# A change to a kernel

A Trainium2 kernel in Tile. Each change is traced through the code before it is run; then its result is given, and at the end why.

## The inputs

From the reference program:

~~~python
D_MODEL = 1024
BATCH = 1
SEQ = 128
DEPTH = 1
DEC_BATCH = 1
DEC_SEQ = 1024
PAST_LEN = 256
GRID_W = 64
EPS = 1e-6
A_HEADS = 4
A_HEAD_DIM = 128
A_WIDTH = A_HEADS * A_HEAD_DIM
CHUNK = 128
MLA_HEADS = 4
QK_NOPE = 128
QK_ROPE = 64
V_HEAD = 128
B_WIDTH = MLA_HEADS * V_HEAD
Q_RANK = 256
KV_RANK = 128
AXIS_PAIRS = QK_ROPE // 4
ROPE_THETA = 10000.0
Q_BLOCK = 128
ATTN_SCALE = 1.0 / math.sqrt(QK_NOPE + QK_ROPE)
IN_WIDTHS = (A_WIDTH, A_WIDTH, A_WIDTH, Q_RANK, KV_RANK, QK_ROPE, B_WIDTH)
IN_WIDTH = 3 * A_WIDTH + Q_RANK + KV_RANK + QK_ROPE + B_WIDTH
MIX_WIDTH = A_WIDTH + B_WIDTH
kernel_name = 'hymba_chunkmlp_mla_diffusion_step'
_drawn_inputs = setup_inputs
def setup_inputs(seed: int = 0) -> dict:
    key = jax.random.key(seed)
    ks = jax.random.split(key, 20)
    def nrm(k, shape, scale=1.0):
        return jax.random.normal(k, shape, jnp.float32) * scale
    return {
        'x_prompt': nrm(ks[0], (BATCH, SEQ, D_MODEL)),
        'x_sample': nrm(ks[1], (DEC_BATCH, DEC_SEQ, D_MODEL)),
        'cache_ckv': nrm(ks[2], (DEC_BATCH, DEPTH, PAST_LEN, KV_RANK)),
        'cache_krope': nrm(ks[3], (DEC_BATCH, DEPTH, PAST_LEN, QK_ROPE)),
        'c': nrm(ks[4], (DEC_BATCH, D_MODEL)),
        'c_ctx': nrm(ks[5], (D_MODEL,)),
        'norm_g': 1.0 + nrm(ks[6], (DEPTH, D_MODEL), 0.02),
        'w_ada': nrm(ks[7], (DEPTH, D_MODEL, 3 * D_MODEL), D_MODEL ** -0.5),
        'b_ada': nrm(ks[8], (DEPTH, 3 * D_MODEL), 0.01),
        'w_in': nrm(ks[9], (DEPTH, D_MODEL, IN_WIDTH), D_MODEL ** -0.5),
        'w_s': nrm(ks[10], (DEPTH, A_HEADS, CHUNK, CHUNK), CHUNK ** -0.5),
        'b_s': nrm(ks[11], (DEPTH, A_HEADS, CHUNK), 0.02),
        'g_v': 1.0 + nrm(ks[12], (DEPTH, A_HEADS, A_HEAD_DIM), 0.02),
        'q_norm_g': 1.0 + nrm(ks[13], (DEPTH, Q_RANK), 0.02),
        'w_uq': nrm(ks[14], (DEPTH, Q_RANK, MLA_HEADS * (QK_NOPE + QK_ROPE)), Q_RANK ** -0.5),
        'kv_norm_g': 1.0 + nrm(ks[15], (DEPTH, KV_RANK), 0.02),
        'w_ukv': nrm(ks[16], (DEPTH, KV_RANK, MLA_HEADS * (QK_NOPE + V_HEAD)), KV_RANK ** -0.5),
        'w_o': nrm(ks[17], (DEPTH, MIX_WIDTH, D_MODEL), MIX_WIDTH ** -0.5),
        'final_g': 1.0 + nrm(ks[18], (D_MODEL,), 0.02),
    }
def setup_inputs(seed=0):
    import zlib
    import numpy as np
    out = dict(_drawn_inputs(seed))
    spreads = {}
    factors = {'cache_ckv': 7.759,
     'cache_krope': 8.0,
     'norm_g': 3.154,
     'b_ada': 5.478,
     'b_s': 65.832,
     'g_v': 73.047,
     'q_norm_g': 23.493,
     'kv_norm_g': 22.283,
     'final_g': 23.186}
    for name, (base, spread) in spreads.items():
        noise = np.random.default_rng([zlib.crc32(name.encode()), seed]).standard_normal(out[name].shape)
        drawn = base * np.exp(spread * noise) if base else spread * noise
        out[name] = __import__('jax').numpy.asarray(drawn.astype(out[name].dtype))
    for name, factor in factors.items():
        out[name] = (out[name] * factor).astype(out[name].dtype)
    return out
~~~

## The kernel

This version passes the check below.

~~~python
import math
from contextlib import ExitStack
import concourse.bass as bass
import concourse.tile as tile
from concourse import mybir
from concourse.masks import make_identity
from concourse._compat import with_exitstack
F32 = mybir.dt.float32
F32R = mybir.dt.float32r
BF16 = mybir.dt.bfloat16
I32 = mybir.dt.int32
AF = mybir.ActivationFunctionType
ALU = mybir.AluOpType
AX = mybir.AxisListType
PSUM = bass.MemoryType.PSUM
P = 128
NT = 9
NS = 8
NK = 8
GW = 3 * P
EPS = 1e-6
ATTN_SCALE = 1.0 / math.sqrt(192.0)
CTX0 = 9 * P
def f32(ap):
    return ap.bitcast(F32)
@with_exitstack
def tile_hymba_step(ctx: ExitStack, tc: tile.TileContext, I, O):
    nc = tc.nc
    V, S, G, T = nc.vector, nc.scalar, nc.gpsimd, nc.tensor
    def opened(name, bufs=1, space=None, side=None):
        kw = dict(name=name, bufs=bufs, reuse_waits="tile")
        if space is not None:
            kw["space"] = space
        if side is not None:
            kw["side"] = side
        cm = tc.tile_pool(**kw)
        return cm, cm.__enter__()
    def closed(cm):
        cm.__exit__(None, None, None)
    def lo_of(lo, src, hi):
        V.tensor_tensor(lo, src, f32(hi), op=ALU.subtract)
    def pool_copy(out, in_):
        G.tensor_scalar(out, in_, 1.0, 0.0, op0=ALU.mult, op1=ALU.add)
    def rsqrt(pool, v, n, tag):
        r = pool.tile([P, n], F32, tag=f"{tag}r", name=f"{tag}r")
        t = pool.tile([P, n], F32, tag=f"{tag}t", name=f"{tag}t")
        w = pool.tile([P, n], F32, tag=f"{tag}w", name=f"{tag}w")
        V.tensor_scalar(t.bitcast(I32), v.bitcast(I32), 1, None, op0=ALU.logical_shift_right)
        V.tensor_scalar(r.bitcast(I32), t.bitcast(I32), -1, 0x5F3759DF, op0=ALU.mult, op1=ALU.add)
        V.tensor_scalar(w, v, -0.5, None, op0=ALU.mult)
        for _ in range(3):
            V.tensor_tensor(t, r, r, op=ALU.mult)
            V.tensor_tensor(t, t, w, op=ALU.mult)
            V.scalar_tensor_tensor(r, t, 1.5, r, op0=ALU.add, op1=ALU.mult)
        return r
    def mean_eps(pool, ssq, n, width, tag):
        v = pool.tile([P, n], F32, tag=f"{tag}v", name=f"{tag}v")
        V.tensor_scalar(v, ssq, 1.0 / width, EPS, op0=ALU.mult, op1=ALU.add)
        return v
    def passes3(ps, terms):
        n = len(terms)
        for j, (wh, wl, xh, xl) in enumerate(terms):
            T.matmul(ps, wh, xh, start=j == 0, stop=False)
            T.matmul(ps, wh, xl, start=False, stop=False)
            T.matmul(ps, wl, xh, start=False, stop=j == n - 1)
    c_pc, pc = opened("pc", side="right")
    c_mx, mx = opened("mx", side="right")
    c_mc, mc = opened("mc", side="right")
    c_sm, sm = opened("sm", bufs=2, side="right")
    c_pt, pst = opened("pst", bufs=2, space=PSUM)
    c_pa, psa = opened("psa", bufs=6, space=PSUM)
    ident = pc.tile([P, P], F32, tag="ident", name="ident")
    make_identity(nc, ident)
    ones = pc.tile([P, P], F32, tag="ones", name="ones")
    V.memset(ones, 1.0)
    cst = pc.tile([P, 64], F32, tag="cst", name="cst")
    nc.sync.dma_start(cst, I["cst"])
    condT = cst[:, 0:16].rearrange("p (c k) -> p c k", c=2)
    normg = cst[:, 16:24]
    badaT = cst[:, 24:48].rearrange("p (k j) -> p k j", j=3)
    gvT = cst[:, 48:52]
    qgT = cst[:, 52:54]
    cs = pc.tile([P, 2, 8], F32, tag="cs", name="cs")
    S.activation(cs, condT, AF.Silu)
    at = pc.tile([P, 8, 2, 2], F32, tag="at", name="at")
    gateT = pc.tile([P, 2, 8], F32, tag="gateT", name="gateT")
    scl = pc.tile([P, NT], F32, tag="scl", name="scl")
    nscl = pc.tile([P, NT], F32, tag="nscl", name="nscl")
    mixA = mx.tile([P, 4, NT * P], F32, tag="mixA", name="mixA")
    c_ht, ht = opened("ht", side="left")
    c_w1, w1 = opened("w1", side="left")
    c_va, va = opened("va", side="left")
    c_vb, vb = opened("vb", side="left")
    def slot(i, name, shape, dt=F32):
        return (va if i < 8 else vb).tile([P] + shape, dt, tag=f"S{i}", name=name)
    hh, hl = {}, {}
    for k in range(NK):
        for g in range(3):
            hh[k, g] = ht.tile([P, GW], F32R, tag=f"hh{k}{g}", name=f"hh{k}{g}")
            hl[k, g] = ht.tile([P, GW], F32R, tag=f"hl{k}{g}", name=f"hl{k}{g}")
    wvr, xt = {}, {}
    wvh, wvl, wqh, wql = {}, {}, {}, {}
    def load_wv(k):
        wvr[k] = w1.tile([P, 512], F32, tag="wr", name=f"wvr{k}", bufs=2)
        nc.sync.dma_start(wvr[k], I["w_v"][k])
    def load_x(t, i):
        xt[t] = slot(i, f"x{t}", [1024])
        nc.sync.dma_start(xt[t], I["x"][t])
    def normalise(ts_, on_dve):
        n = len(ts_)
        ssq = vb.tile([P, 3], F32, tag="ssq", name=f"ssq{ts_[0]}", bufs=2)
        for j, t in enumerate(ts_):
            junk = vb.tile([P, 1024], BF16, tag="junk", name=f"junk{t}")
            S.activation(junk, xt[t], AF.Square, accum_out=ssq[:, j : j + 1])
        v = mean_eps(vb, ssq[:, :n], n, 1024.0, f"x{n}")
        r = rsqrt(vb, v, n, f"x{n}")
        for j, t in enumerate(ts_):
            if on_dve:
                V.tensor_scalar(xt[t], xt[t], r[:, j : j + 1], None, op0=ALU.mult)
            else:
                S.activation(xt[t], xt[t], AF.Copy, scale=r[:, j : j + 1])
    def split_w1(k, raw, n, pre):
        h_ = w1.tile([P, n], F32R, tag=f"wh{k}", name=f"{pre}h{k}")
        l_ = w1.tile([P, n], F32R, tag=f"wl{k}", name=f"{pre}l{k}")
        pool_copy(h_, raw)
        G.tensor_tensor(l_, raw, f32(h_), op=ALU.subtract)
        return h_, l_
    def matvec(acc, chunk, cond, k0=0):
        if k0 == 0:
            V.tensor_scalar(acc, chunk[0], cs[:, cond, 0:1], None, op0=ALU.mult)
        for kk in range(0 if k0 else 1, len(chunk)):
            V.scalar_tensor_tensor(acc, chunk[kk], cs[:, cond, k0 + kk : k0 + kk + 1], acc, op0=ALU.mult, op1=ALU.add)
    def load_ada(k, cond, slots):
        out = []
        for hf_ in range(2):
            ch = slot(slots[hf_], f"ada{k}{cond}{hf_}", [4, 256])
            nc.sync.dma_start(ch, I["ada_ss"][k][:, hf_ * 4 : hf_ * 4 + 4, :])
            out += [ch[:, i, :] for i in range(4)]
        return out
    def acc_tile(name):
        return va.tile([P, 256], F32, tag="acc", name=name, bufs=2)
    def mod_sum(k, cond, acc, ps):
        T.matmul(ps[:, 0:1], acc[:, 0:128], ones[:, 0:1], start=True, stop=True)
        T.matmul(ps[:, 1:2], acc[:, 128:256], ones[:, 0:1], start=True, stop=True)
        md = va.tile([P, 2], F32, tag="md", name=f"md{k}{cond}", bufs=2)
        V.tensor_tensor(md, ps, badaT[:, k, 0:2], op=ALU.add)
        V.scalar_tensor_tensor(at[:, k, cond, 1:2], md[:, 1:2], 1.0, normg[:, k : k + 1], op0=ALU.add, op1=ALU.mult)
        V.tensor_copy(at[:, k, cond, 0:1], md[:, 0:1])
    def transposes(k, ts_, ps):
        for j, t in enumerate(ts_):
            T.transpose(ps[:, j * P : (j + 1) * P], xt[t][:, k * P : (k + 1) * P], ident)
    def modulate(k, g, c0, c1, ps, cond):
        w = c1 - c0
        hf = va.tile([P, GW], F32, tag="hf", name=f"hf{k}{g}{c0}", bufs=3)
        S.activation(hh[k, g][:, c0:c1], ps, AF.Identity, bias=at[:, k, cond, 0:1], scale=at[:, k, cond, 1:2])
        S.activation(hf[:, :w], ps, AF.Identity, bias=at[:, k, cond, 0:1], scale=at[:, k, cond, 1:2])
        lo_of(hl[k, g][:, c0:c1], hf[:, :w], hh[k, g][:, c0:c1])
    def v_terms(k, t, acc):
        g, j = t // 3, t % 3
        sl = slice(j * P, (j + 1) * P)
        a, b = hh[k, g][:, sl], hl[k, g][:, sl]
        T.matmul(acc, a, wvh[k], start=k == 0, stop=False)
        T.matmul(acc, a, wvl[k], start=False, stop=False)
        T.matmul(acc, b, wvh[k], start=False, stop=k == NK - 1)
    ada, accs = {}, {}
    def prep(k):
        if k + 1 < NK:
            ada[k + 1] = load_ada(k + 1, 0, ADA[(k + 1) % 3])
            load_wv(k + 1)
        accs[k] = acc_tile(f"acc{k}0")
        matvec(accs[k], ada[k], 0)
        wvh[k], wvl[k] = split_w1(k, wvr[k], 512, "v")
    def stage_h(k, g):
        ts_ = [3 * g, 3 * g + 1, 3 * g + 2][: 3 if g < 2 else 2]
        w = len(ts_) * P
        ps = pst.tile([P, 512], F32, tag="t", name=f"xT{k}{g}")
        transposes(k, ts_, ps)
        if g == 0:
            mod_sum(k, 0, accs[k], ps[:, 384:386])
        modulate(k, g, 0, w, ps[:, :w], 0)
    ADA = ((0, 1), (2, 3), (4, 5))
    for t in (0, 1, 2):
        load_x(t, 6 + t)
    ada[0] = load_ada(0, 0, ADA[0])
    load_wv(0)
    for t in (3, 4, 5):
        load_x(t, 6 + t)
    normalise([0, 1, 2], True)
    normalise([3, 4, 5], False)
    wsT = vb.tile([P, 4, P], F32, tag="wsT", name="wsT")
    bsb = vb.tile([P, 4, P], F32, tag="bsb", name="bsb")
    kvg = mc.tile([P, P], F32, tag="kvg", name="kvg")
    w2raw, w2hi, w2lo = {}, {}, {}
    def load_w2(i):
        w2raw[i] = slot(4 + i % 2, f"w2r{i}", [8, P])
        nc.sync.dma_start(w2raw[i], I["w_t"][i])
    def split_w2(i):
        a, b = ((0, 1), (2, 3), (6, 7))[i % 3]
        w2hi[i] = slot(a, f"w2h{i}", [8, P], F32R)
        w2lo[i] = slot(b, f"w2l{i}", [8, P], F32R)
        pool_copy(w2hi[i], w2raw[i])
        lo_of(w2lo[i], w2raw[i], w2hi[i])
    RING = ((8, 9), (6, 7), (8, 9), (6, 7), (8, 9), (11, 8), (9, 11), (8, 9))
    cada = {}
    def ctx_load(k):
        cada[k] = load_ada(k, 1, RING[k])
    def ctx_sum(k):
        acc = acc_tile(f"acc{k}1")
        matvec(acc, cada[k], 1)
        def fin():
            ps = psa.tile([P, 512], F32, tag="acc", name=f"cps{k}")
            mod_sum(k, 1, acc, ps[:, 0:2])
        return fin
    vacc = {}
    for t in range(6):
        vacc[t] = psa.tile([P, 512], F32, tag="acc", name=f"vacc{t}")
    for k in range(NK + 1):
        if k < NK:
            prep(k)
            stage_h(k, 0)
            stage_h(k, 1)
        if k == 7:
            load_x(6, 10)
            load_x(7, 11)
            nc.sync.dma_start(wsT, I["wsT"])
            nc.sync.dma_start(bsb, I["b_s"].broadcast_to([P, 512]))
            nc.sync.dma_start(kvg, I["kv_g"].broadcast_to([P, P]))
            normalise([6, 7], False)
            ctx_load(0)
            ctx_load(1)
            load_w2(0)
            load_w2(1)
        if k > 0:
            for t in range(6):
                v_terms(k - 1, t, vacc[t])
    gv = {}
    def v_post(ts_):
        n = len(ts_)
        ssv = vb.tile([P, 3, 4], F32, tag="ssv", name=f"ssv{ts_[0]}", bufs=2)
        for j, t in enumerate(ts_):
            gv[t] = vb.tile([P, 4, P], F32, tag="gv", name=f"gv{t}", bufs=3)
            S.activation(gv[t], vacc[t].rearrange("p (h d) -> p h d", h=4), AF.Gelu_apprx_tanh)
            sq = vb.tile([P, 4, P], F32, tag="junk", name=f"sq{t}")
            G.tensor_tensor(sq, gv[t], gv[t], op=ALU.mult)
            V.tensor_reduce(ssv[:, j, :], sq, axis=AX.X, op=ALU.add)
        flat = ssv[:, :n, :].rearrange("p t h -> p (t h)")
        v = mean_eps(vb, flat, 4 * n, float(P), f"vv{n}")
        r = rsqrt(vb, v, 4 * n, f"vv{n}")
        for j, t in enumerate(ts_):
            rb = r[:, 4 * j : 4 * j + 4].unsqueeze(2).broadcast_to([P, 4, P])
            G.tensor_tensor(gv[t], gv[t], rb, op=ALU.mult)
    def chunk_mix(t):
        ps = pst.tile([P, 512], F32, tag="t", name=f"mixp{t}")
        for h in range(4):
            T.matmul(ps[:, h * P : (h + 1) * P], gv[t][:, h, :], wsT[:, h, :], start=True, stop=True)
        for h in range(4):
            V.scalar_tensor_tensor(
                mixA[:, h, t * P : (t + 1) * P], ps[:, h * P : (h + 1) * P], gvT[:, h : h + 1], bsb[:, h, :],
                op0=ALU.mult, op1=ALU.add,
            )
    stage_h(0, 2)
    v_post([0, 1, 2])
    for t in (6, 7):
        vacc[t] = psa.tile([P, 512], F32, tag="acc", name=f"vacc{t}")
    csum = {}
    for k in range(1, NK + 1):
        if k < NK:
            stage_h(k, 2)
        for t in (6, 7):
            v_terms(k - 1, t, vacc[t])
        if k == 2:
            split_w2(0)
        if k == 3:
            csum[0] = ctx_sum(0)
            ctx_load(2)
        if k == 4:
            for t in (0, 1, 2):
                chunk_mix(t)
            v_post([3, 4, 5])
        if k == 5:
            csum[0]()
            split_w2(1)
            load_w2(2)
        if k == 6:
            csum[1] = ctx_sum(1)
            ctx_load(3)
    load_x(8, 10)
    def channels(i, g, between=None):
        blk, h = divmod(i, 4)
        ps = psa.tile([P, 512], F32, tag="acc", name=f"tp{i}{g}")
        passes3(ps[:, :GW], [(w2hi[i][:, k, :], w2lo[i][:, k, :], hh[k, g], hl[k, g]) for k in range(NK)])
        gc = slice(g * GW, (g + 1) * GW)
        if blk == 2:
            S.activation(mixB[:, h, gc], ps[:, :GW], AF.Silu)
        else:
            tmp = va.tile([P, GW], F32, tag="hf", name=f"tmp{i}{g}", bufs=3)
            S.activation(tmp, ps[:, :GW], AF.Gelu_apprx_tanh if blk == 0 else AF.Silu)
            if between is not None:
                between()
            G.tensor_tensor(mixA[:, h, gc], mixA[:, h, gc], tmp, op=ALU.mult)
    def ctx_h(k):
        ps = pst.tile([P, 512], F32, tag="t", name=f"xT8{k}")
        transposes(k, [8], ps)
        modulate(k, 2, 2 * P, 3 * P, ps[:, :P], 1)
    v_post([6, 7])
    normalise([8], False)
    for n, (i, g) in enumerate(((0, 0), (0, 1), (1, 0), (1, 1), (2, 0), (2, 1))):
        k = n + 2
        csum[k] = ctx_sum(k)
        if k + 2 < NK:
            ctx_load(k + 2)
        channels(i, g)
        csum[k - 1]()
        if n == 0:
            for t in (3, 4, 5):
                chunk_mix(t)
        if n == 1:
            for t in (6, 7):
                chunk_mix(t)
        if n == 2:
            split_w2(2)
            load_w2(3)
        if n >= 2:
            ctx_h(n - 2)
            if n >= 4:
                ctx_h(n - 0)
    csum[7]()
    ctx_h(2)
    ctx_h(3)
    ctx_h(6)
    ctx_h(7)
    load_w2(4)
    vacc[8] = psa.tile([P, 512], F32, tag="acc", name="vacc8")
    for k in range(NK):
        v_terms(k, 8, vacc[8])
    v_post([8])
    channels(0, 2, between=lambda: chunk_mix(8))
    split_w2(3)
    channels(1, 2)
    split_w2(4)
    channels(2, 2)
    closed(c_vb)
    c_mb, mb = opened("mb", side="right")
    mixB = mb.tile([P, 4, NT * P], F32, tag="mixB", name="mixB")
    c_vg, vg = opened("vg", side="left")
    def gate_sums(j):
        out = [acc_tile(f"accg{j}{cond}") for cond in range(2)]
        for hf_ in range(2):
            ch = vg.tile([P, 4, 256], F32, tag="ada", name=f"adag{j}{hf_}", bufs=2)
            nc.sync.dma_start(ch, I["ada_g"][j][:, 4 * hf_ : 4 * hf_ + 4, :])
            for cond in range(2):
                matvec(out[cond], [ch[:, i, :] for i in range(4)], cond, 4 * hf_)
        return out
    def gate_cols(j, accs_):
        ps = pst.tile([P, 512], F32, tag="t", name=f"gps{j}")
        for cond in range(2):
            for i in range(2):
                c0 = 2 * cond + i
                T.matmul(ps[:, c0 : c0 + 1], accs_[cond][:, i * P : (i + 1) * P], ones[:, 0:1], start=True, stop=True)
        for cond in range(2):
            V.tensor_tensor(gateT[:, cond, 2 * j : 2 * j + 2], ps[:, 2 * cond : 2 * cond + 2], badaT[:, 2 * j : 2 * j + 2, 2], op=ALU.add)
    for i in range(3, 12):
        if i + 2 < 12:
            load_w2(i + 2)
        gs = gate_sums(i - 4) if 4 <= i < 8 else None
        for g in range(3):
            channels(i, g)
            if g == 0 and i + 2 < 12:
                split_w2(i + 2)
        if gs is not None:
            gate_cols(i - 4, gs)
        if i >= 4:
            k = i - 4
            raw = w1.tile([P, 512], F32, tag="wr", name=f"wqr{k}", bufs=2)
            nc.sync.dma_start(raw[:, :448], I["w_q"][k])
            wqh[k], wql[k] = split_w1(k, raw[:, :448], 448, "q")
    closed(c_vg)
    closed(c_va)
    c_zp, zp = opened("zp", side="right")
    zt = {}
    cqh = zp.tile([P, 2, NT * P], F32R, tag="cqh", name="cqh")
    cql = zp.tile([P, 2, NT * P], F32R, tag="cql", name="cql")
    wfh = zp.tile([P, 2, 4, P], F32R, tag="wfh", name="wfh")
    wfl = zp.tile([P, 2, 4, P], F32R, tag="wfl", name="wfl")
    wrh = zp.tile([P, 2, 256], F32R, tag="wrh", name="wrh")
    wrl = zp.tile([P, 2, 256], F32R, tag="wrl", name="wrl")
    rope = zp.tile([P, 2, NS, 64], F32, tag="rope", name="rope")
    nc.sync.dma_start(rope, I["rope"])
    wuv = pc.tile([P, 4, P], F32, tag="wuv", name="wuv")
    nc.sync.dma_start(wuv, I["w_uv"])
    def fold(h):
        raw = w1.tile([P, 512], F32, tag="wr", name=f"fr{h}", bufs=2)
        nc.sync.dma_start(raw[:, :384], I["w_qk"][h])
        ps = pst.tile([P, 512], F32, tag="t", name=f"fold{h}")
        for q in range(2):
            T.matmul(ps[:, q * P : (q + 1) * P], raw[:, q * P : (q + 1) * P], raw[:, 256:384], start=True, stop=True)
        for q in range(2):
            src = ps[:, q * P : (q + 1) * P]
            S.activation(wfh[:, q, h, :], src, AF.Copy, scale=qgT[:, q : q + 1])
            V.scalar_tensor_tensor(wfl[:, q, h, :], src, qgT[:, q : q + 1], f32(wfh[:, q, h, :]), op0=ALU.mult, op1=ALU.subtract)
    for h in range(4):
        fold(h)
    rraw = w1.tile([P, 512], F32, tag="wr", name="rraw", bufs=2)
    nc.sync.dma_start(rraw, I["w_uqr"])
    for q in range(2):
        src = rraw[:, q * 256 : (q + 1) * 256]
        S.activation(wrh[:, q, :], src, AF.Copy, scale=qgT[:, q : q + 1])
        V.scalar_tensor_tensor(wrl[:, q, :], src, qgT[:, q : q + 1], f32(wrh[:, q, :]), op0=ALU.mult, op1=ALU.subtract)
    kvn = zp.tile([P, NT, P], F32, tag="kvn", name="kvn")
    krd = zp.tile([P, NT, 2, 64], F32, tag="krd", name="krd")
    def z_stats(t, ps):
        zt[t] = zp.tile([P, 448], F32, tag="z", name=f"z{t}", bufs=2)
        zs = zt[t]
        ssz = sm.tile([P, 2], F32, tag="ssz", name=f"ssz{t}")
        j1 = sm.tile([P, 256], BF16, tag="j1", name=f"j1{t}", bufs=1)
        S.activation(j1, ps[:, 0:256], AF.Square, accum_out=ssz[:, 0:1])
        S.activation(j1[:, :128], ps[:, 256:384], AF.Square, accum_out=ssz[:, 1:2])
        S.copy(zs, ps[:, :448])
        v = sm.tile([P, 2], F32, tag="zv", name=f"zv{t}")
        V.tensor_scalar(v[:, 0:1], ssz[:, 0:1], 1.0 / 256.0, EPS, op0=ALU.mult, op1=ALU.add)
        V.tensor_scalar(v[:, 1:2], ssz[:, 1:2], 1.0 / 128.0, EPS, op0=ALU.mult, op1=ALU.add)
        r = rsqrt(sm, v, 2, "z")
        V.tensor_scalar(scl[:, t : t + 1], r[:, 0:1], ATTN_SCALE, None, op0=ALU.mult)
        V.tensor_scalar(nscl[:, t : t + 1], r[:, 0:1], -ATTN_SCALE, None, op0=ALU.mult)
        V.scalar_tensor_tensor(kvn[:, t, :], zs[:, 256:384], r[:, 1:2], kvg, op0=ALU.mult, op1=ALU.mult)
        kr = zs[:, 384:448]
        if t < NS:
            t1 = sm.tile([P, 64], F32, tag="kr1", name=f"kr1{t}")
            t2 = sm.tile([P, 64], F32, tag="kr2", name=f"kr2{t}")
            G.tensor_tensor(t1, kr, rope[:, 0, t, :], op=ALU.mult)
            G.tensor_tensor(t2[:, 0:32], kr[:, 32:64], rope[:, 1, t, 0:32], op=ALU.mult)
            G.tensor_tensor(t2[:, 32:64], kr[:, 0:32], rope[:, 1, t, 32:64], op=ALU.mult)
            G.tensor_tensor(krd[:, t, 0, :], t1, t2, op=ALU.add)
            G.tensor_tensor(krd[:, t, 1, :], t1, t2, op=ALU.add)
        else:
            G.tensor_copy(krd[:, t, 0, :], kr)
            G.tensor_copy(krd[:, t, 1, :], kr)
            nc.sync.dma_start(O["new_ckv"], kvn[:, t, :])
            nc.sync.dma_start(O["new_krope"], kr)
    def cq_transpose(t):
        ps = pst.tile([P, 512], F32, tag="t", name=f"cqT{t}")
        for q in range(2):
            T.transpose(ps[:, q * P : (q + 1) * P], zt[t][:, q * P : (q + 1) * P], ident)
        src = ps[:, 0:256].rearrange("p (q c) -> p q c", q=2)
        dh = cqh[:, :, t * P : (t + 1) * P]
        S.copy(dh, src)
        lo_of(cql[:, :, t * P : (t + 1) * P], src, dh)
    for t in range(NT):
        g, j = t // 3, t % 3
        sl = slice(j * P, (j + 1) * P)
        ps = psa.tile([P, 512], F32, tag="acc", name=f"zacc{t}")
        for k in range(NK):
            a, b = hh[k, g][:, sl], hl[k, g][:, sl]
            T.matmul(ps[:, :448], a, wqh[k], start=k == 0, stop=False)
            T.matmul(ps[:, :448], a, wql[k], start=False, stop=False)
            T.matmul(ps[:, :448], b, wqh[k], start=False, stop=k == NK - 1)
        z_stats(t, ps)
        if t > 0:
            cq_transpose(t - 1)
    cq_transpose(NT - 1)
    closed(c_w1)
    closed(c_ht)
    c_kv, kv = opened("kv", side="left")
    c_q2, qp2 = opened("q2", side="left")
    c_q1, qp1 = opened("q1", side="left")
    c_q0, qp0 = opened("q0", side="left")
    qpool = {0: qp0, 1: qp1, 2: qp2}
    kch = kv.tile([P, 11 * P], F32R, tag="kch", name="kch")
    kcl = kv.tile([P, 11 * P], F32R, tag="kcl", name="kcl")
    krh = kv.tile([P, 11 * P], F32R, tag="krh", name="krh")
    krl = kv.tile([P, 11 * P], F32R, tag="krl", name="krl")
    vh = kv.tile([P, 11, P], F32R, tag="vh", name="vh")
    vl = kv.tile([P, 11, P], F32R, tag="vl", name="vl")
    qnh, qnl, qr = {}, {}, {}
    def q_alloc(g):
        pl = qpool[g]
        nr = 3 if g < 2 else 2
        qnh[g] = pl.tile([P, 4, GW], F32R, tag="qnh", name=f"qnh{g}")
        qnl[g] = pl.tile([P, 4, GW], F32R, tag="qnl", name=f"qnl{g}")
        qr[g] = (pl.tile([P, 4, nr * P], F32R, tag="qrr", name=f"qrr{g}"), pl.tile([P, 4, GW], F32R, tag="qru", name=f"qru{g}"))
    def q_nope(g, h):
        ps = psa.tile([P, 512], F32, tag="acc", name=f"qn{g}{h}")
        gc = slice(g * GW, (g + 1) * GW)
        passes3(ps[:, :GW], [(wfh[:, q, h, :], wfl[:, q, h, :], cqh[:, q, gc], cql[:, q, gc]) for q in range(2)])
        S.copy(qnh[g][:, h, :], ps[:, :GW])
        lo_of(qnl[g][:, h, :], ps[:, :GW], qnh[g][:, h, :])
    def q_rope(t):
        g, j = t // 3, t % 3
        ps = psa.tile([P, 512], F32, tag="acc", name=f"qr{t}")
        sl = slice(t * P, (t + 1) * P)
        passes3(ps[:, :256], [(cqh[:, q, sl], cql[:, q, sl], wrh[:, q, :], wrl[:, q, :]) for q in range(2)])
        p4 = ps[:, :256].rearrange("p (h r) -> p h r", h=4)
        un = zp.tile([P, 4, 64], F32, tag="qun", name=f"qun{t}", bufs=2)
        S.copy(un, p4)
        srcs = [un]
        if t < NS:
            r1 = zp.tile([P, 4, 64], F32, tag="qr1", name=f"qr1{t}", bufs=2)
            r2 = zp.tile([P, 4, 64], F32, tag="qr2", name=f"qr2{t}", bufs=2)
            cb = rope[:, 0, t, :].unsqueeze(1).broadcast_to([P, 4, 64])
            sb = rope[:, 1, t, :].unsqueeze(1).broadcast_to([P, 4, 64])
            V.tensor_tensor(r1, p4, cb, op=ALU.mult)
            V.tensor_tensor(r2[:, :, 0:32], p4[:, :, 32:64], sb[:, :, 0:32], op=ALU.mult)
            V.tensor_tensor(r2[:, :, 32:64], p4[:, :, 0:32], sb[:, :, 32:64], op=ALU.mult)
            G.tensor_tensor(r1, r1, r2, op=ALU.add)
            srcs = [r1, un]
        return srcs
    def q_rope_T(t, srcs):
        g, j = t // 3, t % 3
        tp = pst.tile([P, 512], F32, tag="t", name=f"qrT{t}")
        for s_, src in enumerate(srcs):
            for pr in range(2):
                c0 = (2 * s_ + pr) * P
                T.transpose(tp[:, c0 : c0 + P], src[:, 2 * pr : 2 * pr + 2, :].rearrange("p h r -> p (h r)"), ident)
        dsts = list(qr[g]) if t < NS else [qr[g][1]]
        sl = slice(j * P, (j + 1) * P)
        for s_, dst in enumerate(dsts):
            d4 = dst.rearrange("p (a b) t -> p a b t", b=2)[:, :, :, sl]
            src = tp[:, s_ * 256 : (s_ + 1) * 256].rearrange("p (a t) -> p a t", a=2)
            for par in range(2):
                own = slice(64 * par, 64 * par + 64)
                oth = slice(64 - 64 * par, 128 - 64 * par)
                S.copy(d4[own, :, par, :], src[own])
                V.tensor_tensor(d4[oth, :, par, :], src[own], f32(d4[own, :, par, :]), op=ALU.subtract)
    def keys(t0, n):
        for kind in range(2):
            ps = pst.tile([P, 512], F32, tag="t", name=f"kT{t0}{kind}")
            for i in range(n):
                src = kvn[:, t0 + i, :] if kind == 0 else krd[:, t0 + i, :, :].rearrange("p a r -> p (a r)")
                T.transpose(ps[:, i * P : (i + 1) * P], src, ident)
            sl = slice(t0 * P, (t0 + n) * P)
            dh, dl = (kch, kcl) if kind == 0 else (krh, krl)
            S.copy(dh[:, sl], ps[:, : n * P])
            lo_of(dl[:, sl], ps[:, : n * P], dh[:, sl])
        pool_copy(vh[:, t0 : t0 + n, :], kvn[:, t0 : t0 + n, :])
        lo_of(vl[:, t0 : t0 + n, :], kvn[:, t0 : t0 + n, :], vh[:, t0 : t0 + n, :])
    ctxr = zp.tile([P, 3, 256], F32, tag="ctxr", name="ctxr")
    nc.sync.dma_start(ctxr, I["ctx"])
    for i, (dh, dl) in enumerate(((kch[:, CTX0:], kcl[:, CTX0:]), (krh[:, CTX0:], krl[:, CTX0:]),
                                  (vh[:, 9:, :].rearrange("p a r -> p (a r)"), vl[:, 9:, :].rearrange("p a r -> p (a r)")))):
        pool_copy(dh, ctxr[:, i, :])
        lo_of(dl, ctxr[:, i, :], dh)
    for g in range(3):
        q_alloc(g)
    pend = None
    for g in range(3):
        for h in range(4):
            q_nope(g, h)
            if h < 3:
                nxt = (3 * g + h, q_rope(3 * g + h))
                if pend is not None:
                    q_rope_T(*pend)
                pend = nxt
        if g == 0:
            keys(0, 4)
            keys(4, 4)
            keys(8, 1)
    q_rope_T(*pend)
    closed(c_zp)
    closed(c_pa)
    c_at, ap_ = opened("at", side="right")
    c_po, pso = opened("pso", bufs=1, space=PSUM)
    c_ps, pss = opened("pss", bufs=2, space=PSUM)
    es = {}
    s2 = pss.tile([P, 2, 256], F32, tag="s2", name="s2", bufs=1)
    def softmax(t, h, parts):
        m = sm.tile([P, 2], F32, tag="m", name=f"m{t}{h}", bufs=4)
        for i, (src, _) in enumerate(parts):
            V.tensor_reduce(m[:, i : i + 1], src, axis=AX.X, op=ALU.max)
        nb = sm.tile([P, 1], F32, tag="nb", name=f"nb{t}{h}", bufs=4)
        if len(parts) == 2:
            V.scalar_tensor_tensor(nb, m[:, 0:1], m[:, 1:2], nscl[:, t : t + 1], op0=ALU.max, op1=ALU.mult)
        else:
            V.tensor_tensor(nb, m[:, 0:1], nscl[:, t : t + 1], op=ALU.mult)
        e = ap_.tile([P, 1280], F32, tag="e", name=f"e{t}{h}", bufs=6)
        es[t, h] = e
        su = sm.tile([P, 2], F32, tag="su", name=f"su{t}{h}", bufs=4)
        w = 0
        for i, (src, n) in enumerate(parts):
            S.activation(e[:, w : w + n], src, AF.Exp, bias=nb, scale=scl[:, t : t + 1], accum_out=su[:, i : i + 1])
            w += n
        rs = sm.tile([P, 1], F32, tag="rs", name=f"rs{t}{h}", bufs=4)
        if len(parts) == 2:
            V.tensor_tensor(rs, su[:, 0:1], su[:, 1:2], op=ALU.add)
            V.reciprocal(rs, rs)
        else:
            V.reciprocal(rs, su[:, 0:1])
        G.tensor_scalar(e[:, :w], e[:, :w], rs, 0.0, op0=ALU.mult, op1=ALU.add)
    def logits(ps, qs, sl):
        qh_, ql_, qr_ = qs
        T.matmul(ps, qh_, kch[:, sl], start=True, stop=False)
        T.matmul(ps, qh_, kcl[:, sl], start=False, stop=False)
        T.matmul(ps, ql_, kch[:, sl], start=False, stop=False)
        T.matmul(ps, qr_, krh[:, sl], start=False, stop=False)
        T.matmul(ps, qr_, krl[:, sl], start=False, stop=True)
    def score_steps(t, h):
        g, j = t // 3, t % 3
        sl = slice(j * P, (j + 1) * P)
        a, b = qnh[g][:, h, sl], qnl[g][:, h, sl]
        unrot = qr[g][1][:, h, sl]
        c_ = s2[:, h % 2, :]
        if t == NS:
            def own():
                logits(c_[:, :P], (a, b, unrot), slice(NS * P, NT * P))
                softmax(t, h, [(c_[:, :P], P)])
            return [(0.6, own)]
        rot = qr[g][0][:, h, sl]
        cell = {}
        def lat(half):
            if half == 0:
                cell["s"] = pss.tile([P, 2, 512], F32, tag="s1", name=f"s1{t}{h}", bufs=2)
            logits(cell["s"][:, half, :], (a, b, rot), slice(half * 512, half * 512 + 512))
        def con():
            logits(c_, (a, b, unrot), slice(CTX0, CTX0 + 256))
            softmax(t, h, [(cell["s"].rearrange("p a c -> p (a c)"), 1024), (c_, 256)])
        return [(1.08, lambda: lat(0)), (1.08, lambda: lat(1)), (0.55, con)]
    otile = {}
    def value_steps(t, pr):
        kts = list(range(8)) + [9, 10] if t < NS else [8]
        n = len(kts)
        ns = (n + 1) // 2
        pts = {}
        hs = (2 * pr, 2 * pr + 1)
        def cols(i):
            return [c for c in (2 * i, 2 * i + 1) if c < n]
        def tr(i):
            ps = pst.tile([P, 512], F32, tag="t", name=f"pT{t}{pr}_{i}")
            w = 0
            for c in cols(i):
                for h in hs:
                    T.transpose(ps[:, w : w + P], es[t, h][:, c * P : (c + 1) * P], ident)
                    w += P
            ph = ap_.tile([P, 512], F32R, tag="ph", name=f"ph{t}{pr}_{i}", bufs=4)
            pl = ap_.tile([P, 512], F32R, tag="pl", name=f"pl{t}{pr}_{i}", bufs=4)
            S.copy(ph[:, :w], ps[:, :w])
            lo_of(pl[:, :w], ps[:, :w], ph[:, :w])
            pts[i] = (ph, pl)
        def av(i):
            if i == 0 and pr == 0:
                otile[t] = pso.tile([P, 512], F32, tag="o", name=f"o{t}")
            o = otile[t][:, pr * 256 : pr * 256 + 256]
            ph, pl = pts[i]
            for x, c in enumerate(cols(i)):
                kt, sl = kts[c], slice(x * 256, x * 256 + 256)
                T.matmul(o, vh[:, kt, :], ph[:, sl], start=c == 0, stop=False)
                T.matmul(o, vh[:, kt, :], pl[:, sl], start=False, stop=False)
                T.matmul(o, vl[:, kt, :], ph[:, sl], start=False, stop=c == n - 1)
        cell = {}
        def fin1():
            cell["os"] = ap_.tile([P, 256], F32, tag="os", name=f"os{t}{pr}", bufs=2)
            S.copy(cell["os"], otile[t][:, pr * 256 : pr * 256 + 256])
        def fin2():
            ps = pst.tile([P, 512], F32, tag="t", name=f"at{t}{pr}")
            for x, h in enumerate(hs):
                T.matmul(ps[:, x * P : (x + 1) * P], wuv[:, h, :], cell["os"][:, x * P : (x + 1) * P], start=True, stop=True)
            d = mixB[:, hs[0] : hs[1] + 1, t * P : (t + 1) * P]
            V.tensor_tensor(d, d, ps[:, :256].rearrange("p (h c) -> p h c", h=2), op=ALU.mult)
        return ns, tr, av, fin1, fin2
    def merged(a, b):
        ta, tb = sum(x for x, _ in a) or 1.0, sum(x for x, _ in b) or 1.0
        ia = ib = 0
        da = db = 0.0
        while ia < len(a) or ib < len(b):
            if ib >= len(b) or (ia < len(a) and da / ta <= db / tb):
                da += a[ia][0]
                a[ia][1]()
                ia += 1
            else:
                db += b[ib][0]
                b[ib][1]()
                ib += 1
    wo_raw, woh, wol = {}, {}, {}
    def wo_piece(pool, rawpool, k):
        r = rawpool.tile([P, 1024], F32, tag="wor", name=f"wor{k}", bufs=1)
        nc.sync.dma_start(r, I["w_o"][k])
        woh[k] = pool.tile([P, 1024], F32R, tag=f"woh{k}", name=f"woh{k}")
        wol[k] = pool.tile([P, 1024], F32R, tag=f"wol{k}", name=f"wol{k}")
        pool_copy(woh[k], r)
        lo_of(wol[k], r, woh[k])
    order = [0, 1, 2, 3, 4, 5, 6, 8, 7]
    heads = [(t, h) for t in order for h in range(4)]
    pairs = [(t, p_) for t in order for p_ in range(2)]
    LAG = 2
    items = []
    done = []
    def advance(steps, drain=False):
        while len(items) > (0 if drain else LAG):
            it, i, last = items.pop(0)
            steps.append((0.65, lambda it=it, i=i: it[2](i)))
            while done:
                steps.append((0.45, done.pop(0)))
            if last:
                steps.append((0.0, it[3]))
                done.append(it[4])
        if drain:
            while done:
                steps.append((0.45, done.pop(0)))
    def value_stream(pair, drain=False):
        it = value_steps(*pair)
        steps = []
        for i in range(it[0]):
            steps.append((0.44, lambda i=i: it[1](i)))
            items.append((it, i, i == it[0] - 1))
            advance(steps)
        if drain:
            advance(steps, drain=True)
        return steps
    merged(score_steps(*heads[0]), [])
    for c in range(len(pairs)):
        sc = [s_ for i in (2 * c + 1, 2 * c + 2) if i < len(heads) for s_ in score_steps(*heads[i])]
        merged(sc, value_stream(pairs[c - 1]) if c > 0 else [])
        if c == 11:
            closed(c_q0)
            closed(c_q1)
            c_wo, wo = opened("wo", side="left")
        if c >= 12 and c < 17:
            wo_piece(wo, wo, c - 12)
    closed(c_ps)
    c_pw, psw = opened("psw", bufs=5, space=PSUM)
    mh, ml, xr = {}, {}, {}
    def mix_split(pool, t):
        mh[t] = pool.tile([P, 8, P], F32R, tag="mh", name=f"mh{t}", bufs=2)
        ml[t] = pool.tile([P, 8, P], F32R, tag="ml", name=f"ml{t}", bufs=2)
        sl = slice(t * P, (t + 1) * P)
        for i, src in enumerate((mixA, mixB)):
            ks = slice(4 * i, 4 * i + 4)
            S.copy(mh[t][:, ks, :], src[:, :, sl])
            lo_of(ml[t][:, ks, :], src[:, :, sl], mh[t][:, ks, :])
    def out_terms(t, ps, c0, c1, ks):
        for k in ks:
            a, b = mh[t][:, k, :], ml[t][:, k, :]
            T.matmul(ps, a, woh[k][:, c0:c1], start=k == 0, stop=False)
            T.matmul(ps, a, wol[k][:, c0:c1], start=False, stop=False)
            T.matmul(ps, b, woh[k][:, c0:c1], start=False, stop=k == NK - 1)
    wps = {}
    for t in (8, 0):
        mix_split(wo, t)
        wps[t] = [psw.tile([P, 512], F32, tag="w", name=f"w{t}{i}") for i in range(2)]
    early = [
        (0.65, lambda t=t, i=i, k=k: out_terms(t, wps[t][i], 512 * i, 512 * i + 512, [k]))
        for k in range(5) for t in (8, 0) for i in range(2)
    ]
    merged(value_stream(pairs[-1], drain=True), early)
    closed(c_at)
    c_ep, ep = opened("ep", side="right")
    for k in (5, 6, 7):
        wo_piece(ep, wo, k)
    fg = ep.tile([P, 1024], F32, tag="fg", name="fg")
    nc.sync.dma_start(fg, I["final_g"].broadcast_to([P, 1024]))
    gate = {}
    def gate_rows(cond):
        gt = ep.tile([P, 1024], F32, tag="gate", name=f"gate{cond}", bufs=1)
        for hf_ in range(2):
            ps = pst.tile([P, 512], F32, tag="t", name=f"gb{cond}{hf_}")
            for i in range(4):
                k = 4 * hf_ + i
                dg = ep.tile([P, P], F32, tag="dg", name=f"dg{cond}{k}", bufs=2)
                G.tensor_scalar(dg, ident, gateT[:, cond, k : k + 1], 0.0, op0=ALU.mult, op1=ALU.add)
                T.matmul(ps[:, i * P : (i + 1) * P], ones, dg, start=True, stop=True)
            V.tensor_copy(gt[:, hf_ * 512 : hf_ * 512 + 512], ps)
        gate[cond] = gt
    def load_xr(t):
        xr[t] = ep.tile([P, 1024], F32, tag="xr", name=f"xr{t}", bufs=2)
        nc.sync.dma_start(xr[t], I["x"][t])
    def finish(t, parts, last=False):
        y = ep.tile([P, 1024], F32, tag="y", name=f"y{t}", bufs=2)
        gt = gate[0 if t < NS else 1]
        n = len(parts)
        ss = sm.tile([P, 4], F32, tag="fss", name=f"fss{t}")
        for j, (ps, c0, c1) in enumerate(parts):
            V.tensor_tensor(y[:, c0:c1], ps, gt[:, c0:c1], op=ALU.mult)
            V.tensor_tensor(y[:, c0:c1], y[:, c0:c1], xr[t][:, c0:c1], op=ALU.add)
            S.activation(xr[t][:, c0:c1], y[:, c0:c1], AF.Square, accum_out=ss[:, j : j + 1])
            if last:
                V.tensor_tensor(y[:, c0:c1], y[:, c0:c1], fg[:, c0:c1], op=ALU.mult)
        s1 = sm.tile([P, 1], F32, tag="fs1", name=f"fs1{t}")
        V.tensor_reduce(s1, ss[:, :n], axis=AX.X, op=ALU.add)
        v = mean_eps(sm, s1, 1, 1024.0, "f")
        r = rsqrt(sm, v, 1, "f")
        if last:
            S.activation(y[:, 0:512], y[:, 0:512], AF.Copy, scale=r)
            nc.sync.dma_start(O["y"][t][:, 0:512], y[:, 0:512])
            V.tensor_scalar(y[:, 512:1024], y[:, 512:1024], r, None, op0=ALU.mult)
            nc.scalar.dma_start(O["y"][t][:, 512:1024], y[:, 512:1024])
        else:
            V.scalar_tensor_tensor(y, y, r, fg, op0=ALU.mult, op1=ALU.mult)
            nc.sync.dma_start(O["y"][t], y)
    load_xr(8)
    load_xr(0)
    gate_rows(1)
    for k in (5, 6, 7):
        for t in (8, 0):
            for i in range(2):
                out_terms(t, wps[t][i], 512 * i, 512 * i + 512, [k])
    mix_split(wo, 1)
    finish(8, [(wps[8][i], 512 * i, 512 * i + 512) for i in range(2)])
    gate_rows(0)
    finish(0, [(wps[0][i], 512 * i, 512 * i + 512) for i in range(2)])
    worder = [1, 2, 3, 4, 5, 6, 7]
    for n, t in enumerate(worder):
        load_xr(t)
        if n + 1 < len(worder):
            mix_split(wo, worder[n + 1])
        last = n + 1 == len(worder)
        parts = []
        for i, (c0, c1) in enumerate(((0, 512), (512, 768), (768, 1024)) if last else ((0, 512), (512, 1024))):
            ps = psw.tile([P, 512], F32, tag="w", name=f"w{t}{i}")[:, : c1 - c0]
            out_terms(t, ps, c0, c1, range(NK))
            parts.append((ps, c0, c1))
        finish(t, parts, last)
    closed(c_ep)
    closed(c_wo)
    closed(c_q2)
    closed(c_kv)
    closed(c_pw)
    closed(c_po)
    closed(c_pt)
    closed(c_mb)
    closed(c_sm)
    closed(c_mc)
    closed(c_mx)
    closed(c_pc)
def _rope_tables():
    import numpy as np
    n = NS * P
    pos = np.arange(n)
    r = (pos // 64).astype(np.float32)
    c = (pos % 64).astype(np.float32)
    inv = (10000.0 ** (-np.arange(16, dtype=np.float32) / 16)).astype(np.float32)
    ang = np.concatenate([r[:, None] * inv, c[:, None] * inv], axis=-1).astype(np.float32)
    cos, sin = np.cos(ang).astype(np.float32), np.sin(ang).astype(np.float32)
    cc = np.concatenate([cos, cos], axis=-1)
    ss = np.concatenate([-sin, sin], axis=-1)
    return np.stack([cc, ss]).reshape(2, NS, P, 64).transpose(2, 0, 1, 3)
def _layout(inp):
    import numpy as np
    a = {k: np.asarray(v) for k, v in inp.items()}
    d = {}
    d["x"] = np.concatenate([a["x_sample"][0], a["x_prompt"][0]], 0).reshape(NT, P, 1024)
    cst = np.zeros((P, 64), np.float32)
    cst[:, 0:8] = a["c"][0].reshape(8, P).T
    cst[:, 8:16] = a["c_ctx"].reshape(8, P).T
    cst[:, 16:24] = a["norm_g"][0].reshape(8, P).T
    cst[:, 24:48] = a["b_ada"][0].reshape(3, 8, P).transpose(2, 1, 0).reshape(P, 24)
    cst[:, 48:52] = a["g_v"][0].T
    cst[:, 52:54] = a["q_norm_g"][0].reshape(2, P).T
    d["cst"] = cst
    wa = a["w_ada"][0].reshape(8, P, 3, 8, P)
    d["ada_ss"] = wa[:, :, 0:2].transpose(3, 1, 0, 2, 4).reshape(8, P, 8, 256)
    d["ada_g"] = wa[:, :, 2].reshape(8, P, 4, 256).transpose(2, 1, 0, 3)
    w = a["w_in"][0].reshape(8, P, 2496)
    d["w_v"] = w[:, :, 512:1024]
    d["w_q"] = w[:, :, 1536:1984]
    wt = np.concatenate([w[:, :, 0:512], w[:, :, 1024:1536], w[:, :, 1984:2496]], 2)
    d["w_t"] = wt.reshape(8, P, 12, P).transpose(2, 1, 0, 3)
    d["wsT"] = a["w_s"][0].transpose(2, 0, 1)
    d["b_s"] = a["b_s"][0].reshape(1, 512)
    d["kv_g"] = a["kv_norm_g"]
    uq = a["w_uq"][0].reshape(256, 4, 192)
    d["w_uqr"] = uq[:, :, 128:].reshape(2, P, 256).transpose(1, 0, 2).reshape(P, 512)
    ukv = a["w_ukv"][0].reshape(P, 4, 256)
    d["w_qk"] = np.concatenate([uq[:, :, :128].transpose(1, 2, 0), ukv[:, :, :128].transpose(1, 2, 0)], 2)
    d["w_uv"] = ukv[:, :, 128:]
    ck = a["cache_ckv"][0, 0]
    kr = a["cache_krope"][0, 0].T
    d["ctx"] = np.stack([ck.T, np.concatenate([kr, kr], 0), ck.reshape(2, P, P).transpose(1, 0, 2).reshape(P, 256)], 1)
    d["rope"] = _rope_tables()
    d["w_o"] = a["w_o"][0].reshape(8, P, 1024)
    d["final_g"] = a["final_g"].reshape(1, 1024)
    return {k: np.ascontiguousarray(v) for k, v in d.items()}
_OUTS = {"y": (NT, P, 1024), "new_ckv": (P, P), "new_krope": (P, 64)}
def kernel(**inputs):
    import concourse.bacc as bacc
    from concourse.bass_utils import run_bass_kernel_spmd
    lay = _layout(inputs)
    nc = bacc.Bacc("TRN2", target_bir_lowering=False, num_devices=1)
    I = {k: nc.dram_tensor(f"in_{k}", v.shape, mybir.dt.from_np(v.dtype), kind="ExternalInput").ap() for k, v in lay.items()}
    O = {k: nc.dram_tensor(f"out_{k}", s, F32, kind="ExternalOutput").ap() for k, s in _OUTS.items()}
    with tile.TileContext(nc) as tc:
        tile_hymba_step(tc, I, O)
    r = run_bass_kernel_spmd(nc, [{f"in_{k}": v for k, v in lay.items()}], core_ids=[0]).results[0]
    y = r["out_y"].reshape(NT * P, 1024)
    return (
        y[NS * P :].reshape(1, P, 1024),
        y[: NS * P].reshape(1, NS * P, 1024),
        r["out_new_ckv"].reshape(1, 1, P, P),
        r["out_new_krope"].reshape(1, 1, P, 64),
    )
~~~

## The check

Each version is built for the chip and then run in the instruction-level simulator with its race detector on. The run must end, and the outputs must be finite and agree with the reference within bounds. A version can fail by a data race, a semaphore race, a deadlock, NaN or inf, wrong values, a read of memory that it has not written, or a refusal by the build. The simulator fills memory that was never written with NaN and refuses most reads of bytes that still belong to an earlier tile. Tile gives a tile its slot at its first write; tiles of one tag take their slots in the order in which the code first writes them, while other ready work may be reordered; a deadlock over slots is found when the kernel is built.

## Change 1, to the kernel above

~~~diff
--- before.py
+++ after.py
@@ -200,13 +200,20 @@
         w2lo[i] = slot(b, f"w2l{i}", [8, P], F32R)
         pool_copy(w2hi[i], w2raw[i])
         lo_of(w2lo[i], w2raw[i], w2hi[i])
-    RING = ((8, 9), (6, 7), (8, 9), (6, 7), (8, 9), (11, 8), (9, 11), (8, 9))
-    cada = {}
-    def ctx_load(k):
-        cada[k] = load_ada(k, 1, RING[k])
+    RING = (8, 9, 6, 7, 8, 9, 6, 7, 8, 9, 11, 8, 9, 11, 8, 9)
+    chalf = {}
+    def ctx_load(j):
+        if j in chalf or j >= 16:
+            return
+        chalf[j] = slot(RING[j], f"adx{j}", [4, 256])
+        nc.sync.dma_start(chalf[j], I["ada_ss"][j // 2][:, (j % 2) * 4 : (j % 2) * 4 + 4, :])
     def ctx_sum(k):
         acc = acc_tile(f"acc{k}1")
-        matvec(acc, cada[k], 1)
+        for j in (2 * k, 2 * k + 1):
+            matvec(acc, [chalf[j][:, i, :] for i in range(4)], 1, 4 * (j % 2))
+            nxt = j + 4 if j < 6 else j + 3
+            if j < 4 or j >= 8 or nxt in (8, 9, 10):
+                ctx_load(nxt)
         def fin():
             ps = psa.tile([P, 512], F32, tag="acc", name=f"cps{k}")
             mod_sum(k, 1, acc, ps[:, 0:2])
@@ -226,8 +233,8 @@
             nc.sync.dma_start(bsb, I["b_s"].broadcast_to([P, 512]))
             nc.sync.dma_start(kvg, I["kv_g"].broadcast_to([P, P]))
             normalise([6, 7], False)
-            ctx_load(0)
-            ctx_load(1)
+            for j in range(4):
+                ctx_load(j)
             load_w2(0)
             load_w2(1)
         if k > 0:
@@ -272,7 +279,6 @@
             split_w2(0)
         if k == 3:
             csum[0] = ctx_sum(0)
-            ctx_load(2)
         if k == 4:
             for t in (0, 1, 2):
                 chunk_mix(t)
@@ -283,7 +289,6 @@
             load_w2(2)
         if k == 6:
             csum[1] = ctx_sum(1)
-            ctx_load(3)
     load_x(8, 10)
     def channels(i, g, between=None):
         blk, h = divmod(i, 4)
@@ -307,8 +312,6 @@
     for n, (i, g) in enumerate(((0, 0), (0, 1), (1, 0), (1, 1), (2, 0), (2, 1))):
         k = n + 2
         csum[k] = ctx_sum(k)
-        if k + 2 < NK:
-            ctx_load(k + 2)
         channels(i, g)
         csum[k - 1]()
         if n == 0:
@@ -867,6 +870,7 @@
     d["w_o"] = a["w_o"][0].reshape(8, P, 1024)
     d["final_g"] = a["final_g"].reshape(1, 1024)
     return {k: np.ascontiguousarray(v) for k, v in d.items()}
+_ORDERED = {mybir.EngineType.SP}
 _OUTS = {"y": (NT, P, 1024), "new_ckv": (P, P), "new_krope": (P, 64)}
 def kernel(**inputs):
     import concourse.bacc as bacc
@@ -875,7 +879,7 @@
     nc = bacc.Bacc("TRN2", target_bir_lowering=False, num_devices=1)
     I = {k: nc.dram_tensor(f"in_{k}", v.shape, mybir.dt.from_np(v.dtype), kind="ExternalInput").ap() for k, v in lay.items()}
     O = {k: nc.dram_tensor(f"out_{k}", s, F32, kind="ExternalOutput").ap() for k, s in _OUTS.items()}
-    with tile.TileContext(nc) as tc:
+    with tile.TileContext(nc) as tc, tc.manual_schedule(engines=_ORDERED):
         tile_hymba_step(tc, I, O)
     r = run_bass_kernel_spmd(nc, [{f"in_{k}": v for k, v in lay.items()}], core_ids=[0]).results[0]
     y = r["out_y"].reshape(NT * P, 1024)
~~~

### Trace

1. The diff, hunk by hunk.
 - `RING` becomes 16 flat slot numbers. `cada` becomes `chalf`, and `ctx_load(j)` loads one half, a [128, 4, 256] F32 tile in tag `S{RING[j]}`.
 - `ctx_sum(k)` calls `matvec` once per half and issues further loads inside itself.
 - At `k == 7` the first loads are j = 0..3.
 - The calls `ctx_load(2)`, `ctx_load(3)` and `ctx_load(k + 2)` go.
 - `_ORDERED` names the SP engine, and the build enters `tc.manual_schedule(engines=_ORDERED)`.

2. Is each half in the slot it had before? The old pairs read in order are 8,9 | 6,7 | 8,9 | 6,7 | 8,9 | 11,8 | 9,11 | 8,9, and the new tuple is 8,9,6,7,8,9,6,7,8,9,11,8,9,11,8,9. They are equal entry by entry. The source index `[j // 2][:, (j % 2) * 4 : ...]` equals the old `[k][:, hf_ * 4 : ...]`. Shape and dtype also match the old `load_ada` tiles, so no tag grows.

3. Is every half loaded before it is read? The rule is `nxt = j + 4 if j < 6 else j + 3`, gated by `j < 4 or j >= 8 or nxt in (8, 9, 10)`.
 - Before any sum: 0, 1, 2, 3.
 - Sum 0: j=0 loads 4, j=1 loads 5.
 - Sum 1: j=2 loads 6, j=3 loads 7.
 - Sum 2: j=4 loads 8, j=5 loads 9.
 - Sum 3: j=6 gives 9, already in `chalf`, so it returns; j=7 loads 10.
 - Sum 4: j=8 loads 11, j=9 loads 12.
 - Sum 5: j=10 loads 13, j=11 loads 14.
 - Sum 6: j=12 loads 15, and j=13 gives 16, which returns on `j >= 16`.
 - Sum 7: j=14 and j=15 give 17 and 18, which return.
 All 16 halves are loaded once. The tightest are 11, loaded in sum 4 and read in sum 5, and 15, loaded in sum 6 and read in sum 7. No `chalf[j]` lookup misses.

4. Does a load take a slot whose old tile is read later in the code?
 - S8 holds x2, 0, 4, 8, 11, 14. Each load follows the `matvec` of its predecessor: 4 after 0, 8 after 4, 11 after 8, 14 after 11.
 - S9 holds x3, 1, 5, 9, 12, 15, with loads after 1, 5, 9 and 12. Half 9 is requested at j=5, just after half 5 was read.
 - S6 holds x0, 2, 6, then `w2h2`; S7 holds x1, 3, 7, then `w2l2`. Loads 6 and 7 follow the reads of 2 and 3. `split_w2(2)` runs at n == 2, after sum 3 at n == 1 read 6 and 7.
 - S11 holds x5, x7, 10, 13. x7 is last read by the transposes of `stage_h(7, 2)`, before the n loop. Load 10 comes at n == 1, and 13 follows the read of 10.
 x0 to x3 are last transposed by `stage_h(7, 0)` and `stage_h(7, 1)`, which stand above the `k == 7` block. Within each tag, the last read always precedes the next first write in the code.

5. Is the sum itself unchanged? `matvec(acc, chunk, 1, 0)` starts with `tensor_scalar` on `cs[:, 1, 0:1]` and adds kk = 1..3. The call with `k0 = 4` skips the start and runs kk = 0..3 on `cs[:, cond, 4..7]`. That is eight products in the old order, into one `acc`. The in-place read-after-write chain on VectorE needs semaphores, which Tile emits from its access history. The gate code already uses `k0 = 4` the same way, so the branch is well defined: `range(0 if k0 else 1, len(chunk))`.

6. `acc` has two buffers. From k = 2 on, `ctx_sum(k)` allocates the accumulator for k while k - 1 still awaits its `fin`. By then k - 2 has been closed: `csum[0]()` at k == 5 precedes `ctx_sum(2)`, and `csum[k - 1]()` runs in each trip of the n loop. Two are live at most, and the diff does not move these calls.

7. Can SP, held to code order, deadlock? A cycle would need a DMA on SP that waits on an instruction that depends on a later SP DMA. Most sync DMAs are therefore examined in order.
 - Start: `cst`, x0..x2, ada0, wv0, x3..x5 fill fresh slots.
 - `prep(k)` loads ada k+1 into the slots of ada k-2, read two trips earlier. It loads `wr`, two deep, over wv k-1, split one trip earlier.
 - `k == 7`: x6 and x7 go over x4 and x5, already transposed by `stage_h(7, 1)`. Then wsT, bsb and kvg, halves 0..3, and w2 raws 0 and 1 over slots 4 and 5, last used by ada5.
 - `g == 2` loop: half 4 waits on a VectorE read of half 0, which needs only half 0 and the already loaded `cst`. `load_w2(2)` at k == 5 follows `split_w2(0)` at k == 2. x8 over x6 follows `stage_h(7, 2)`.

8. The rest of SP's order.
 - n loop: halves 8 to 15 as in step 4, and `load_w2(3)` at n == 2 after `split_w2(1)`. `load_w2(4)` comes after `split_w2(2)`.
 - Loop i = 3..11: `load_w2(i + 2)` reuses the slot of raw i, split earlier. At i = 3, raw 5 goes over raw 3, whose split stands after `channels(0, 2)`. Gate chunks (two deep) and wqr (two deep) are each consumed before reuse.
 - z phase: rope, wuv, fr0..3 and rraw, then `new_ckv` and `new_krope` after their producers, then ctxr.
 - Tail: `wor` is one deep, and each `wo_piece` consumes it before the next. xr is two deep: `load_xr(1)` takes the buffer of xr8 and stands after `finish(8)`.
 Every SP DMA waits only on instructions earlier in the code, so code order is itself a valid schedule. A stalled head delays later loads but cannot form a cycle.

9. Does anything rely on SP queue order for data? The Trainium skill's DMA page says DMAs on one queue are not ordered in completion and the completion semaphore must be waited on. Here every load is read by compute or feeds a slot release that Tile tracks, and no DMA reads what another wrote. The one DMA on the scalar queue writes `O["y"][t][:, 512:1024]`, disjoint from the sync half. No race opens.

10. Names and legality: `mybir` is imported at the top, and `_ORDERED` is defined before `kernel` is called. The inner context exits before the `TileContext`, after all instructions are traced. The body of `manual_schedule` is not printed, so its treatment of release records is not settled here. No new operand kind, engine or PSUM access appears.

11. Weighing: the halves cover 0..15 once, the slots match, the sums keep their order and the fixed SP order agrees with code order. The riskiest new access is the load of half 11 into S8 inside sum 4, closed by `matvec(acc, [chalf[j][:, i, :] ...` for j = 8 standing before `ctx_load(nxt)`. The remaining risk is a slot deadlock from the fixed order, for which no cycle is found. The forecast is a pass.

Verdict before the run: it passes the check (chance of passing: 87 in 100).

### Result

The version passed the check.

## Why change 1 passed

A near version deadlocked:

~~~text
DeadlockException: Deadlock detected!
Tile gv6_990 (needed by I-991, InstActivation from kernel.py::242) is waiting for a slot of tag 'gv' of pool 'vb' (bufs=3); all of that tag's slots are held by gv3_881, gv4_886, gv5_891.
If the tiles on a line above must be live at the same time, raise bufs= for their tag or give some of them another tag.
  line 878, in kernel: with tile.TileContext(nc, linearize=True) as tc:
~~~

From that version to this one (the hunks that bear on the fault; 5 others are left out):

~~~diff
--- before.py
+++ after.py
@@ -868,4 +871,5 @@
     d["final_g"] = a["final_g"].reshape(1, 1024)
     return {k: np.ascontiguousarray(v) for k, v in d.items()}
+_ORDERED = {mybir.EngineType.SP}
 _OUTS = {"y": (NT, P, 1024), "new_ckv": (P, P), "new_krope": (P, 64)}
 def kernel(**inputs):
@@ -876,5 +880,5 @@
     I = {k: nc.dram_tensor(f"in_{k}", v.shape, mybir.dt.from_np(v.dtype), kind="ExternalInput").ap() for k, v in lay.items()}
     O = {k: nc.dram_tensor(f"out_{k}", s, F32, kind="ExternalOutput").ap() for k, s in _OUTS.items()}
-    with tile.TileContext(nc, linearize=True) as tc:
+    with tile.TileContext(nc) as tc, tc.manual_schedule(engines=_ORDERED):
         tile_hymba_step(tc, I, O)
     r = run_bass_kernel_spmd(nc, [{f"in_{k}": v for k, v in lay.items()}], core_ids=[0]).results[0]
~~~

The weakest place is scheduling order. The code traces `v_post([6, 7])` before the `n` loop, while `chunk_mix(3)` to `chunk_mix(5)` run inside it at `n == 0`. Tag `gv` has `bufs=3`, so gv6's first write needs a slot that one of those later-traced mixes frees.

The near version used `linearize=True`, which on this evidence held all instructions to code order. Its message fits exactly: gv6, written by an activation, waits while gv3, gv4 and gv5 hold every slot.

This version replaces that with `tc.manual_schedule(engines=_ORDERED)` and `_ORDERED = {mybir.EngineType.SP}`. Only SP is fixed, and SP carries just the sync DMAs. The compute engines may still run the three mixes before gv6. Those mixes need `wsT` and `bsb`, which SP issues at `k == 7`, and gv3 to gv5, so no later SP load stands in the way.

The half loads are safe because the last read of each slot's previous tile stands before the load: a `matvec` where that tile is a half, and transposes where it is one of x0 to x3 or x7. The unmodified kernel has the same `gv` order and is protected by free scheduling. The deciding rule, slot at first write with other ready work reorderable, comes from the check's text and agrees with the message; the behaviour of `manual_schedule` is inferred from its argument and the result.

On a chip. No chip run of this version is shown, and a pass in the simulator leaves that open.

The trace in hindsight. The forecast was right, but its deadlock argument held a false premise. Step 8 decided it: "so code order is itself a valid schedule" is false. In code order gv6 and gv7 come before the mixes of gv3 to gv5, and three slots cannot hold them. Step 11's "the fixed SP order agrees with code order" is true of SP, but it does not make code order valid for the other engines. Step 4's "Within each tag" holds for the S tags listed there and not for `gv`. Step 3's list of the tightest halves leaves out 13, loaded in sum 5 and read in sum 6; no lookup misses for it. What holds is narrower: no SP load needed by those mixes comes after them.

Recounted and true: the 16 ring entries, the loads of halves 0 to 15, and the slot histories of S6, S7, S8, S9 and S11. Step 10 left the body of `manual_schedule` open; the pass settles that it builds here.

To carry over. When a change fixes the order of one engine or of all, replay every tag's first writes and last reads in code order, tags the diff never touches included, and check which engines must stay free to reorder.
